# SBUF placement of the first norm's squares buffer in the prologue of a two-layer attention, pooling, Fourier and MoE kernel

A Trainium2 kernel in raw Bass, reviewed for correctness before it was run.

## The reference

~~~python
import math
import jax, jax.numpy as jnp
from jax import lax
import numpy as np
D_MODEL = 1024
BATCH = 1
SEQ = 256
DEPTH = 2
CTX_LEN = 256
GRID_W = 64
N_HEADS = 8
QK_NOPE = 64
QK_ROPE = 32
QK_DIM = QK_NOPE + QK_ROPE
V_DIM = 64
Q_LORA = 384
KV_LORA = 256
ROPE_BASE = 10000.0
Q_BLOCK = 128
ATTN_W = N_HEADS * V_DIM
ATTN_SCALE = QK_DIM ** -0.5
POOL_WINDOWS = (2, 4, 8, 16)
POOL_GROUPS = 4
POOL_GC = 128
POOL_W = POOL_GROUPS * POOL_GC
FFT_GROUPS = 4
FFT_GC = 128
FFT_W = FFT_GROUPS * FFT_GC
N_BRANCH = 3
OFF_Q = 0
OFF_KV = OFF_Q + Q_LORA
OFF_KR = OFF_KV + KV_LORA
OFF_POOL = OFF_KR + QK_ROPE
OFF_FFT = OFF_POOL + POOL_W
OFF_GATE = OFF_FFT + FFT_W
IN_COLS = OFF_GATE + N_BRANCH * D_MODEL
D_FF = 2816
N_EXPERTS = 8
TOP_K = 2
D_FF_EXPERT = 2816
N_DENSE = (DEPTH + 1) // 2
N_MOE = DEPTH // 2
EPS = 1e-6
kernel_name = "hybrid_mla_pool_fourier_moe_dit"
def rmsnorm(x, g):
    xf = x.astype(jnp.float32)
    y = xf * lax.rsqrt(jnp.mean(xf * xf, axis=-1, keepdims=True) + EPS)
    return (y * g.astype(jnp.float32)).astype(x.dtype)
def modulate(h, shift, scale):
    return h * (1 + scale) + shift
def axial_rope_tables(n_rows, dtype):
    rows = jnp.repeat(jnp.arange(n_rows, dtype=jnp.float32), GRID_W)
    cols = jnp.tile(jnp.arange(GRID_W, dtype=jnp.float32), n_rows)
    half = QK_ROPE // 2
    inv = ROPE_BASE ** (-jnp.arange(0, half, 2, dtype=jnp.float32) / half)
    ang = jnp.stack([rows[:, None] * inv, cols[:, None] * inv], axis=1)
    return jnp.cos(ang).astype(dtype), jnp.sin(ang).astype(dtype)
def apply_axial_rope(x, cos, sin):
    nf = QK_ROPE // 4
    shp = x.shape
    xr = x.reshape(*shp[:-1], 2, 2, nf)
    mid = (1,) * (x.ndim - 3)
    c = cos.reshape(cos.shape[0], *mid, 2, nf)
    s = sin.reshape(sin.shape[0], *mid, 2, nf)
    x1 = xr[..., 0, :]
    x2 = xr[..., 1, :]
    out = jnp.stack([x1 * c - x2 * s, x2 * c + x1 * s], axis=-2)
    return out.reshape(shp)
def mla_queries(pq, g_q, w_uq):
    q = jnp.einsum('blr,rhd->blhd', rmsnorm(pq, g_q), w_uq)
    return q[..., :QK_NOPE], q[..., QK_NOPE:]
def mla_keys_values(pkv, g_kv, w_ukv):
    kv = jnp.einsum('blr,rhd->blhd', rmsnorm(pkv, g_kv), w_ukv)
    return kv[..., :QK_NOPE], kv[..., QK_NOPE:]
def attend(q_nope, q_rope, k_nope, k_rope, v):
    s = (jnp.einsum('bqhd,bkhd->bhqk', q_nope, k_nope)
         + jnp.einsum('bqhr,bkr->bhqk', q_rope, k_rope))
    p = jax.nn.softmax(s.astype(jnp.float32) * ATTN_SCALE, axis=-1).astype(v.dtype)
    return jnp.einsum('bhqk,bkhd->bqhd', p, v)
def blocked_attend(q_nope, q_rope, k_nope, k_rope, v):
    B, L = q_nope.shape[:2]
    nb = L // Q_BLOCK
    def to_blocks(t):
        return t.reshape(B, nb, Q_BLOCK, *t.shape[2:]).swapaxes(0, 1)
    out = lax.map(lambda qs: attend(qs[0], qs[1], k_nope, k_rope, v),
                  (to_blocks(q_nope), to_blocks(q_rope)))
    return out.swapaxes(0, 1).reshape(B, L, N_HEADS, V_DIM)
def multiscale_pool(p, w_pool, s_pool):
    B, L, _ = p.shape
    pg = p.reshape(B, L, POOL_GROUPS, POOL_GC).astype(jnp.float32)
    cs = jnp.cumsum(pg, axis=1)
    cs = jnp.concatenate([jnp.zeros_like(cs[:, :1]), cs], axis=1)
    win = jnp.array(POOL_WINDOWS, dtype=jnp.int32)
    left = win // 2
    right = win - 1 - left
    t = jnp.arange(L, dtype=jnp.int32)[:, None]
    hi = jnp.minimum(t + right + 1, L)
    lo = jnp.maximum(t - left, 0)
    g = jnp.arange(POOL_GROUPS, dtype=jnp.int32)[None, :]
    window_sum = cs[:, hi, g, :] - cs[:, lo, g, :]
    mean = window_sum / (hi - lo).astype(jnp.float32)[None, :, :, None]
    mixed = (mean - pg).astype(p.dtype)
    y = jnp.einsum('blgc,gcd->blgd', mixed, w_pool)
    return y.reshape(B, L, POOL_W) * s_pool
def fourier_mix(f):
    B, L, _ = f.shape
    fg = f.reshape(B, L, FFT_GROUPS, FFT_GC).astype(jnp.float32)
    fr = jnp.fft.fft2(fg, axes=(1, 3), norm='ortho').real
    return fr.reshape(B, L, FFT_W).astype(f.dtype)
def gated_merge(attn_out, pooled, fourier, gate_pre, w_oa, w_ob, w_oc, w_out):
    B, L = attn_out.shape[:2]
    g = jax.nn.sigmoid(gate_pre).reshape(B, L, N_BRANCH, D_MODEL)
    y = (g[:, :, 0] * (attn_out.reshape(B, L, ATTN_W) @ w_oa)
         + g[:, :, 1] * (pooled @ w_ob)
         + g[:, :, 2] * (fourier @ w_oc))
    return y @ w_out
def token_mixer(h_lat, h_ctx, w_in, b_gate, g_q, w_uq, g_kv, w_ukv, w_pool, s_pool,
                w_oa, w_ob, w_oc, w_out, cos, sin, with_ctx_out):
    p_lat = h_lat @ w_in
    q_nope, q_rope = mla_queries(p_lat[..., OFF_Q:OFF_KV], g_q, w_uq)
    q_rope = apply_axial_rope(q_rope, cos, sin)
    k_nope_l, v_l = mla_keys_values(p_lat[..., OFF_KV:OFF_KR], g_kv, w_ukv)
    k_rope_l = apply_axial_rope(p_lat[..., OFF_KR:OFF_POOL], cos, sin)
    p_ctx_kv = h_ctx @ w_in[:, OFF_KV:OFF_POOL]
    k_nope_c, v_c = mla_keys_values(p_ctx_kv[..., :KV_LORA], g_kv, w_ukv)
    k_rope_c = p_ctx_kv[..., KV_LORA:]
    k_nope = jnp.concatenate([k_nope_c, k_nope_l], axis=1)
    k_rope = jnp.concatenate([k_rope_c, k_rope_l], axis=1)
    v = jnp.concatenate([v_c, v_l], axis=1)
    attn_l = blocked_attend(q_nope, q_rope, k_nope, k_rope, v)
    pool_l = multiscale_pool(p_lat[..., OFF_POOL:OFF_FFT], w_pool, s_pool)
    fft_l = fourier_mix(p_lat[..., OFF_FFT:OFF_GATE])
    out_lat = gated_merge(attn_l, pool_l, fft_l, p_lat[..., OFF_GATE:] + b_gate,
                          w_oa, w_ob, w_oc, w_out)
    if not with_ctx_out:
        return out_lat, None
    p_ctx_q = h_ctx @ w_in[:, OFF_Q:OFF_KV]
    p_ctx_rest = h_ctx @ w_in[:, OFF_POOL:]
    qc_nope, qc_rope = mla_queries(p_ctx_q, g_q, w_uq)
    attn_c = attend(qc_nope, qc_rope, k_nope_c, k_rope_c, v_c)
    pool_c = multiscale_pool(p_ctx_rest[..., :POOL_W], w_pool, s_pool)
    fft_c = fourier_mix(p_ctx_rest[..., POOL_W:POOL_W + FFT_W])
    out_ctx = gated_merge(attn_c, pool_c, fft_c, p_ctx_rest[..., POOL_W + FFT_W:] + b_gate,
                          w_oa, w_ob, w_oc, w_out)
    return out_lat, out_ctx
def swiglu(h, w1, w3, w2):
    return (jax.nn.silu(h @ w1) * (h @ w3)) @ w2
def moe_swiglu(h, w_router, b_router, w1, w3, w2):
    logits = (h @ w_router).astype(jnp.float32) + b_router.astype(jnp.float32)
    top_v, top_i = lax.top_k(logits, TOP_K)
    top_w = jax.nn.softmax(top_v, axis=-1)
    combine = jnp.sum(jax.nn.one_hot(top_i, N_EXPERTS, dtype=jnp.float32) * top_w[..., None],
                      axis=-2).astype(h.dtype)
    out = jnp.zeros_like(h)
    for e in range(N_EXPERTS):
        out = out + combine[..., e:e + 1] * swiglu(h, w1[e], w3[e], w2[e])
    return out
def setup_inputs(seed: int = 0) -> dict:
    key = jax.random.key(seed)
    ks = iter(jax.random.split(key, 40))
    D = D_MODEL
    def nrm(shape, scale):
        return jax.random.normal(next(ks), shape, jnp.float32) * scale
    def gain(shape):
        return 1.0 + nrm(shape, 0.02)
    return {
        'x': nrm((BATCH, SEQ, D), 1.0),
        'c': nrm((BATCH, D), 1.0),
        'ctx': nrm((BATCH, CTX_LEN, D), 1.0),
        'c_ctx': nrm((D,), 1.0),
        'w_mod': nrm((DEPTH, D, 6 * D), 0.5 * D ** -0.5),
        'b_mod': nrm((DEPTH, 6 * D), 0.02),
        'g_norm1': gain((DEPTH, D)),
        'w_in': nrm((DEPTH, D, IN_COLS), D ** -0.5),
        'b_gate': nrm((DEPTH, N_BRANCH * D), 0.02),
        'g_q': gain((DEPTH, Q_LORA)),
        'w_uq': nrm((DEPTH, Q_LORA, N_HEADS, QK_DIM), Q_LORA ** -0.5),
        'g_kv': gain((DEPTH, KV_LORA)),
        'w_ukv': nrm((DEPTH, KV_LORA, N_HEADS, QK_NOPE + V_DIM), KV_LORA ** -0.5),
        'w_pool': nrm((DEPTH, POOL_GROUPS, POOL_GC, POOL_GC), POOL_GC ** -0.5),
        's_pool': 1.0 + nrm((DEPTH, POOL_W), 0.1),
        'w_oa': nrm((DEPTH, ATTN_W, D), ATTN_W ** -0.5),
        'w_ob': nrm((DEPTH, POOL_W, D), POOL_W ** -0.5),
        'w_oc': nrm((DEPTH, FFT_W, D), FFT_W ** -0.5),
        'w_out': nrm((DEPTH, D, D), D ** -0.5),
        'g_norm2': gain((DEPTH, D)),
        'ffn_w1': nrm((N_DENSE, D, D_FF), D ** -0.5),
        'ffn_w3': nrm((N_DENSE, D, D_FF), D ** -0.5),
        'ffn_w2': nrm((N_DENSE, D_FF, D), D_FF ** -0.5),
        'moe_router': nrm((N_MOE, D, N_EXPERTS), D ** -0.5),
        'moe_bias': nrm((N_MOE, N_EXPERTS), 0.01),
        'moe_w1': nrm((N_MOE, N_EXPERTS, D, D_FF_EXPERT), D ** -0.5),
        'moe_w3': nrm((N_MOE, N_EXPERTS, D, D_FF_EXPERT), D ** -0.5),
        'moe_w2': nrm((N_MOE, N_EXPERTS, D_FF_EXPERT, D), D_FF_EXPERT ** -0.5),
        'g_final': gain((D,)),
    }
def reference(x, c, ctx, c_ctx, w_mod, b_mod, g_norm1, w_in, b_gate, g_q, w_uq, g_kv, w_ukv,
              w_pool, s_pool, w_oa, w_ob, w_oc, w_out, g_norm2, ffn_w1, ffn_w3, ffn_w2,
              moe_router, moe_bias, moe_w1, moe_w3, moe_w2, g_final):
    B, L, D = x.shape
    n_ctx = ctx.shape[1]
    rows = L // GRID_W
    cos, sin = axial_rope_tables(rows, x.dtype)
    xc = ctx
    cond_lat = jax.nn.silu(c)
    cond_ctx = jax.nn.silu(c_ctx)
    for layer in range(DEPTH):
        last = layer == DEPTH - 1
        mod_l = (cond_lat @ w_mod[layer] + b_mod[layer])[:, None, :]
        sh1, sc1, gt1, sh2, sc2, gt2 = jnp.split(mod_l, 6, axis=-1)
        n_mc = 2 if last else 6
        mod_c = cond_ctx @ w_mod[layer][:, :n_mc * D] + b_mod[layer][:n_mc * D]
        mods_c = jnp.split(mod_c, n_mc)
        h_l = modulate(rmsnorm(x, g_norm1[layer]), sh1, sc1)
        h_c = modulate(rmsnorm(xc, g_norm1[layer]), mods_c[0], mods_c[1])
        out_l, out_c = token_mixer(h_l, h_c, w_in[layer], b_gate[layer], g_q[layer], w_uq[layer],
                                   g_kv[layer], w_ukv[layer], w_pool[layer], s_pool[layer],
                                   w_oa[layer], w_ob[layer], w_oc[layer], w_out[layer],
                                   cos, sin, not last)
        x = x + gt1 * out_l
        if not last:
            xc = xc + mods_c[2] * out_c
        h_l = modulate(rmsnorm(x, g_norm2[layer]), sh2, sc2)
        if last:
            h = h_l
        else:
            h_c = modulate(rmsnorm(xc, g_norm2[layer]), mods_c[3], mods_c[4])
            h = jnp.concatenate([h_c, h_l], axis=1)
        if layer % 2 == 0:
            y = swiglu(h, ffn_w1[layer // 2], ffn_w3[layer // 2], ffn_w2[layer // 2])
        else:
            y = moe_swiglu(h, moe_router[layer // 2], moe_bias[layer // 2],
                           moe_w1[layer // 2], moe_w3[layer // 2], moe_w2[layer // 2])
        if last:
            x = x + gt2 * y
        else:
            x = x + gt2 * y[:, n_ctx:]
            xc = xc + mods_c[5] * y[:, :n_ctx]
    return rmsnorm(x, g_final)
_drawn_inputs = setup_inputs
def setup_inputs(seed=0):
    import zlib
    import numpy as np
    out = dict(_drawn_inputs(seed))
    spreads = {}
    factors = {'ctx': 3.38,
     'g_norm1': 5.706,
     'b_gate': 8.0,
     'g_q': 8.0,
     'g_kv': 8.0,
     'g_norm2': 3.626,
     'moe_bias': 3.604,
     'g_final': 2.732}
    for name, (base, spread) in spreads.items():
        noise = np.random.default_rng([zlib.crc32(name.encode()), seed]).standard_normal(out[name].shape)
        drawn = base * np.exp(spread * noise) if base else spread * noise
        out[name] = __import__('jax').numpy.asarray(drawn.astype(out[name].dtype))
    for name, factor in factors.items():
        out[name] = (out[name] * factor).astype(out[name].dtype)
    return out
~~~

## The kernel before

This version failed with a data race:

~~~text
RaceCondition: Single-core race (core 0)
WRITE(mw_b_111) without proper synchronization with prior op WRITE(sq_ends_113) which is DVE instruction #8, but this WRITE is only synchronized with DVE instructions through #0. The current op is SDMA packets on HWDGE queue of SP (qSPDynamicHW) engines 0,1,2,3,4,5,6,7,8,9,10,11,12,13,14,15 (#28 on engine 0).
Prior Instruction I-4757 : DVE TensorTensor wait:S[norm_add]>=2 out=[dt.float32@sq_ends_113_set:[[1536, 128], [1, 512]]] in=[dt.float32@sq_ends_113_set:[[1536, 128], [1, 512]], dt.float32@sq_ends_113_set+512:[[1536, 128], [1, 512]]] op=AluOpType.add  update:S[norm_add]++1
Current Instruction I-183 :  SP DMACopy out=[dt.float32@mw_b_111_set+7168:[[8192, 128], [1, 1024]]] in=[dt.float32@in_early_set+1966080:[[1024, 128], [1, 1024]]] queue=qSPDynamicHW mode=Copy oob_is_err=True cce_op=AluOpType.bypass single_packet=False ant_dge_precooked=True  update:S[early_in3]+=16
~~~

Parts that the change does not touch are left out, as marked.

~~~python
import concourse.bass as bass
from concourse import mybir
from concourse.alu_op_type import AluOpType as ALU
ACT = mybir.ActivationFunctionType
F32 = mybir.dt.float32
F32R = mybir.dt.float32r
I32 = mybir.dt.int32
U32 = mybir.dt.uint32
AX = mybir.AxisListType.X
P = 128
D = 1024
KD = D // P
SEQ = 256
T = 2 * SEQ
DEPTH = 2
HEADS = 8
NOPE = 64
ROPE = 32
QK = NOPE + ROPE
VD = 64
Q_LORA = 384
KV_LORA = 256
KQ = Q_LORA // P
KKV = KV_LORA // P
SCALE = float(QK) ** -0.5
GROUPS = 4
PAD = 8
PW = SEQ + 2 * PAD
BRANCH_W = 512
KB = BRANCH_W // P
BRANCHES = 3
FF = 2816
NF = FF // P
EXPERTS = 8
EPS = 1e-6
MODS = 6 * KD
SPLIT_BLOCKS = 16
DIRECT_BLOCKS = 8
STAGE = 11
SPLIT = 3
DIRECT = 3
DENSE_STAGE = 3
DENSE_SPLIT = 2
TILES = ["kv0", "kv1", "kr", "q0", "q1", "q2"] + [f"fft{g}" for g in range(GROUPS)] + [f"pool{g}" for g in range(GROUPS)]
NT = len(TILES)
MERGE = [(j, b) for j in range(KD) for b in (1, 2)] + [(j, 0) for j in range(KD)]
NM = len(MERGE)
BESIDE = 2 * KD
UP_FIRST = 12
DOWN = [list(range(UP_FIRST)), list(range(UP_FIRST, NF))]
USLOTS = UP_FIRST
CW = 256
CHUNKS = FF // CW
STEPS = ("ga", "gb", "w")
UNITS = len(STEPS) * CHUNKS
PAIR = 2
SLOTS = 128
LINE = 512
MOE_UNITS = EXPERTS * UNITS
assert UNITS % STAGE == 0 and UNITS % SPLIT == 0 and EXPERTS % PAIR == 0
SCATTER_AT = (1, 2)
GATHER_AT = (4, 6)
def split_stream():
    tiles = []
    for layer in range(DEPTH):
        tiles += [(("in", layer, j), KD) for j in range(NT)]
        tiles += [(("gate", layer, m), KD) for m in range(KD * BRANCHES)]
        tiles += [(("out", layer, j), KD) for j in range(KD)]
        if layer == 0:
            for half, ks in enumerate(DOWN):
                tiles += [((name, i), KD) for i in ks for name in ("upg", "upu")]
                tiles += [(("down", half, j), len(ks)) for j in range(KD)]
    return tiles
TOGETHER = [(("in", layer, 0), ("in", layer, 1)) for layer in range(DEPTH)] + [(("upg", 0), ("upu", 0))]
class Walk:
    def __init__(self):
        self.first, self.step, at, ends = {}, {}, 0, set()
        for key, n in split_stream():
            pair = [p for p in TOGETHER if key in p]
            step = 2 if pair else 1
            start = at - n + 1 if pair and key == pair[0][1] else at
            self.first[key], self.step[key] = start, step
            at += n
            last = start + step * (n - 1)
            ends.add(last)
            self.first[key + ("end",)] = last
        self.blocks = at
        self.units = at // SPLIT_BLOCKS
        assert at % SPLIT_BLOCKS == 0
        ends |= {SPLIT_BLOCKS * (u + 1) - 1 for u in range(self.units)}
        self.marks = sorted(ends)
        self.number = {b: n + 1 for n, b in enumerate(self.marks)}
    def block(self, key, k):
        return self.first[key] + self.step[key] * k
    def tile(self, *key):
        return self.number[self.first[key + ("end",)]]
    def unit(self, u):
        return self.number[SPLIT_BLOCKS * (u + 1) - 1]
    def units_up_to(self, *key):
        return self.first[key + ("end",)] // SPLIT_BLOCKS + 1
EARLY_MODS = 2 * KD
GC = 512
GT = GC // P
GROUP_UNITS = KD // 2
EARLY_GROUPS = EARLY_MODS // GT
EARLY_UNITS = EARLY_GROUPS * GROUP_UNITS
TILE_W = 32
MOD_TILES = [(0, j) for j in range(EARLY_MODS, MODS)] + [(1, j) for j in range(MODS)]
def mod_streams(layer, j):
    return (1,) if layer == 1 and j >= 2 * KD else (0, 1)
def mod_plan():
    plan = {("in", 0, j): n for j, n in enumerate((1, 1, 1, 1, 1, 1, 0, 0, 0, 0, 1, 0, 1, 0))}
    plan |= {("gate", 0, m): 1 + m % 2 for m in range(BESIDE, NM)}
    plan |= {("out", 0, j): 1 for j in range(4)}
    plan |= {("upu", i): 3 if 12 <= i < 18 else 2 for i in range(NF) if i != 4}
    plan |= {("down", 0, j): 1 for j in range(KD)}
    return plan
MOD_FLUSH = [("in", 0, NT - 1), ("out", 0, KD - 2), ("upu", 4), ("down", 1, 3)]
def flush_units(n):
    tiles = [key for key, _ in split_stream()]
    upto = tiles.index(MOD_FLUSH[n])
    return sum(mod_plan().get(key, 0) for key in tiles[:upto + 1])
def direct_stream():
    out = []
    for layer in range(DEPTH):
        out += [("pool", layer), ("v", layer), ("head", layer, 0)]
        for h in range(HEADS):
            if h % 2 == 1 and h + 1 < HEADS:
                out.append(("head", layer, (h + 1) // 2))
            out.append(("proj", layer, h))
        out += [("proj", layer, n) for n in range(HEADS, NM // 2)]
    return out
_ITEMS = HEADS * T // P
FIRST_LAYER = {
    "in_evac": NT - 1, "kr": 6, "zeros": 2, "lsq": KKV + KQ, "lss": KKV + KQ, "lvar": 2, "lstd": 2, "lrstd": 2, "lnorm": KKV + KQ,
    "fa_full": 2 * GROUPS, "fg": 2 * GROUPS, "fb_full": 2 * GROUPS, "br_c": 2 * GROUPS,
    "pads": 1, "win": sum(g + 3 for g in range(GROUPS)), "mixed": GROUPS, "pool_full": GROUPS, "br_b": GROUPS,
    "v_full": T // P, "v_sb": T // P, "qk_full": 3 * HEADS // 2, "qk_rows": 2 * HEADS, "q_rope": 3 * HEADS,
    "s_full": _ITEMS, "max": _ITEMS, "neg_max": _ITEMS, "prob": _ITEMS, "rden": _ITEMS, "pn": _ITEMS,
    "t_full": _ITEMS, "pT": _ITEMS, "pv": _ITEMS, "br_a": 2 * HEADS,
    "gate": KD * BRANCHES, "o_full": KD * BRANCHES, "o_used": KD * BRANCHES, "y_add": 2 * KD,
    "y_hi": KD, "y_lo": KD, "x_mix": KD,
}
_CHUNKS = EXPERTS * CHUNKS
FIRST_PASS = {
    "e_in": 16 * MOE_UNITS // STAGE, "e_hi_done": MOE_UNITS, "e_lo_done": MOE_UNITS, "e_used": MOE_UNITS,
    "et": _CHUNKS, "eu": _CHUNKS, "tr_full": _CHUNKS, "ehT_hi": _CHUNKS, "ehT_lo": _CHUNKS,
    "sel": 2 * EXPERTS, "ga_full": 2 * EXPERTS, "xrow": 2 * EXPERTS, "gt_full": 2 * EXPERTS, "xg_hi": 2 * EXPERTS, "xg_lo": 2 * EXPERTS,
    "st_full": EXPERTS, "selT": EXPERTS, "w_slot": EXPERTS,
    "y_hi_e": 2 * (EXPERTS - 1), "y_lo_e": 2 * (EXPERTS - 1), "sc_full": 4 * (EXPERTS - 1), "x_add": KD * (EXPERTS - 1),
}
def expert_steps(x):
    for c in range(CHUNKS):
        cc = x * CHUNKS + c
        for n, kind in enumerate(STEPS):
            if cc == 0 and kind == "w":
                continue
            yield (3 * cc - 1 + n if cc else n), cc, c, kind
def load_order(walk, direct_at):
    out, seen = [], set()
    def add(item):
        if item not in seen:
            seen.add(item)
            out.append(item)
    def tile(*key):
        for u in range(walk.first[key] // SPLIT_BLOCKS, walk.first[key + ("end",)] // SPLIT_BLOCKS + 1):
            add(("s", u))
    for layer in range(DEPTH):
        for j in range(NT):
            tile("in", layer, j)
        for m in range(2 * DENSE_SPLIT):
            tile("gate", layer, m)
        for key in [("pool", layer), ("v", layer), ("head", layer, 0)]:
            add(("d", direct_at[key]))
        for m in range(KD * BRANCHES):
            tile("gate", layer, m)
            if m % 4 == 2 and m < 2 * (HEADS - 1):
                add(("d", direct_at[("head", layer, m // 4 + 1)]))
            add(("d", direct_at[("proj", layer, m // 2)]))
        for j in range(KD):
            tile("out", layer, j)
        if layer == 0:
            for half, ks in enumerate(DOWN):
                for i in ks:
                    tile("upg", i)
                    tile("upu", i)
                for j in range(KD):
                    tile("down", half, j)
    assert len(out) == walk.units + len(direct_at)
    return out
def build(nc, A):
    walk = Walk()
    direct = direct_stream()
    direct_at = {key: n for n, key in enumerate(direct)}
    base = -(-nc.sbuf_base // LINE) * LINE
    end = nc.sbuf_usable_end
    class Region:
        def __init__(self, at):
            self.at = at
        def line(self):
            self.at = -(-self.at // LINE) * LINE
        def take(self, name, shape, dtype=F32):
            size = 4
            for n in shape[1:]:
                size *= n
            if size >= LINE:
                self.line()
            t = nc.alloc_sbuf_tensor_at(name, shape, dtype, offset=self.at)
            self.at = -(-(self.at + size) // 32) * 32
            assert self.at <= end, (name, self.at - end)
            return t
    fixed = Region(base)
    xT = fixed.take("xT", [P, KD, T])
    y_rows = Region(base).take("y_rows", [P, KD, T], F32R)
    ones = fixed.take("ones", [P, P])
    ident = fixed.take("ident", [P, P])
    iota = fixed.take("iota", [P, P])
    before = fixed.take("before", [P, P])
    cond_in = fixed.take("cond_in", [P, KD, 2])
    cond_t = fixed.take("cond_t", [P, KD, 2])
    cond = fixed.take("cond", [P, KD, 2])
    mod = fixed.take("mod", [P, DEPTH, 2, MODS])
    b_mod = fixed.take("b_mod", [P, DEPTH, MODS])
    gains = fixed.take("gains", [P, 2 * DEPTH + 1, KD])
    coef = fixed.take("coef", [P, 2 * DEPTH, 2, KD])
    b_gate = fixed.take("b_gate", [P, DEPTH, BRANCHES * KD])
    half_b = fixed.take("half_b", [P, DEPTH, BRANCHES * KD])
    s_pool = fixed.take("s_pool", [P, DEPTH, GROUPS])
    g_q = fixed.take("g_q", [P, DEPTH, KQ])
    g_kv = fixed.take("g_kv", [P, DEPTH, KKV])
    router = fixed.take("router", [P, KD, EXPERTS])
    r_bias = fixed.take("r_bias", [P, EXPERTS])
    stat = fixed.take("stat", [P, 4, 4])
    warm = fixed.take("warm", [P, 2])
    fixed.line()
    phase = fixed.at
    dense = Region(phase)
    stage = dense.take("stage", [P, DENSE_STAGE, SPLIT_BLOCKS * P])
    whi = dense.take("whi", [P, DENSE_SPLIT, SPLIT_BLOCKS, P], F32R)
    wlo = dense.take("wlo", [P, DENSE_SPLIT, SPLIT_BLOCKS, P], F32R)
    dw_at = dense.at
    dw = dense.take("dw", [P, DIRECT, DIRECT_BLOCKS, P])
    gw_at = dense.at
    gw = dense.take("gw", [P, 2, D])
    crow = dense.take("crow", [P, 2, D])
    aside = Region(gw_at)
    qT = aside.take("qT", [P, 2, T])
    prob = aside.take("prob", [P, 2, T])
    pT = aside.take("pT", [P, 2, T])
    v_a = aside.take("v_a", [P, 2, HEADS * VD])
    assert aside.at == dense.at
    rope = dense.take("rope", [P, T])
    tables_at = dense.at
    dft_c = dense.take("dft_c", [P, 2 * P])
    dft_l = dense.take("dft_l", [P, 2, 2, SEQ])
    inv_n = dense.take("inv_n", [P, GROUPS, SEQ])
    on_tables = Region(tables_at)
    gate = on_tables.take("gate", [P, T])
    gm = on_tables.take("gm", [P, T])
    on_tables.line()
    rt_at = on_tables.at
    rt = on_tables.take("rt", [P, T])
    assert on_tables.at <= dense.at
    mw_a = Region(dense.at).take("mw_a", [P, EARLY_UNITS // 2, 2, GC])
    h_hi = dense.take("h_hi", [P, KD, T], F32R)
    h_lo_at = dense.at
    h_lo = dense.take("h_lo", [P, KD, T], F32R)
    free = dense.at
    mixer = Region(free)
    br_at = mixer.at
    br = mixer.take("br", [P, BRANCHES, KB, T])
    fg = Region(free + KB * T * 4).take("fg", [P, 2, 2 * SEQ])
    pkv = mixer.take("pkv", [P, KKV, T])
    pq = mixer.take("pq", [P, KQ, T])
    kT = mixer.take("kT", [P, 2, T])
    mixer.line()
    early = Region(mixer.at)
    pf = mixer.take("pf", [P, GROUPS, T])
    pool_in_at = mixer.at + 96
    pool_in = mixer.take("pool_in", [P, GROUPS, 2, PW])
    win = mixer.take("win", [P, 2, 2, PW])
    mixed = br
    v_b = early.take("v_b", [P, 2, HEADS * VD])
    ym_lo = Region(early.at).take("ym_lo", [P, KD, T], F32R)
    yacc = early.take("yacc", [P, KD, T])
    ym_hi = Region(free + KB * T * 4).take("ym_hi", [P, KD, T], F32R)
    nr = Region(free)
    var = nr.take("var", [P, T // P])
    std = nr.take("std", [P, T // P])
    rstd = nr.take("rstd", [P, T // P])
    diag = nr.take("diag", [P, T // P, P])
    nt = nr.take("nt", [P, 2, T])
    hf = nr.take("hf", [P, KD, SEQ])
    sq_between = Region(h_lo_at).take("sq_between", [P, 3, T])
    sq_fin = Region(phase).take("sq_fin", [P, KD, SEQ])
    def squares(tag):
        return {"n1_0": sq_ends, "fin": sq_fin}.get(tag, sq_between)
    def square_slot(tag, k):
        if tag == "fin":
            return k
        return 0 if k == 0 else 1 + (k - 1) % 2
    mw_b = Region(nr.at).take("mw_b", [P, EARLY_UNITS // 2, 2, GC])
    m_rows = Region(end // LINE * LINE - EARLY_GROUPS * GC * 4).take("m_rows", [P, EARLY_GROUPS * GC])
    sq_ends = Region(end // LINE * LINE - EARLY_GROUPS * GC * 4 - 3 * T * 4).take("sq_ends", [P, 3, T])
    cond_32 = Region(rt_at).take("cond_32", [P, KD, TILE_W])
    pick = Region(rt_at + KD * TILE_W * 4).take("pick", [P, 2])
    lr = Region(free)
    lsq = lr.take("lsq", [P, 2, T])
    lstd = lr.take("lstd", [P, 2, T])
    ff = Region(free)
    u_hi = ff.take("u_hi", [P, USLOTS, T], F32R)
    u_lo = ff.take("u_lo", [P, USLOTS, T], F32R)
    ft = ff.take("ft", [P, 2, T])
    fu = ff.take("fu", [P, 2, T])
    ex = Region(phase)
    estage = ex.take("estage", [P, STAGE, 4 * 512])
    ehi = ex.take("ehi", [P, SPLIT, 4 * 512], F32R)
    elo = ex.take("elo", [P, SPLIT, 4 * 512], F32R)
    et = ex.take("et", [P, 2, CW])
    eu = ex.take("eu", [P, 2, CW])
    ehT_hi = ex.take("ehT_hi", [P, 2, 2, SLOTS], F32R)
    ehT_lo = ex.take("ehT_lo", [P, 2, 2, SLOTS], F32R)
    htok = Region(max(ex.at, nr.at))
    htok_hi = htok.take("htok_hi", [P, 2, D], F32R)
    htok_lo = htok.take("htok_lo", [P, 2, D], F32R)
    rt_logit = htok.take("rt_logit", [P, 2, EXPERTS])
    rt_top = htok.take("rt_top", [P, 2, 8])
    rt_index = htok.take("rt_index", [P, 2, 8], U32)
    rt_indexf = htok.take("rt_indexf", [P, 2, 8])
    rt_one = htok.take("rt_one", [P, 2, 2, EXPERTS])
    rt_w = htok.take("rt_w", [P, 2, 5])
    comb = htok.take("comb", [P, 2, 2 * EXPERTS])
    mask = htok.take("mask", [P, 2, EXPERTS])
    posm = htok.take("posm", [P, 2, 2, 2 * EXPERTS])
    most = htok.take("most", [P, 1])
    most_i = htok.take("most_i", [P, 1], I32)
    sel = htok.take("sel", [P, 2, SLOTS], F32R)
    selT = htok.take("selT", [P, 2, SEQ], F32R)
    xg_hi = htok.take("xg_hi", [P, 2, KD, SLOTS], F32R)
    xg_lo = htok.take("xg_lo", [P, 2, KD, SLOTS], F32R)
    w_slot = htok.take("w_slot", [P, 2])
    xrow = htok.take("xrow", [P, D])
    nr.line()
    o_fin = nc.alloc_sbuf_tensor_at("o_fin", [P, KD, SEQ], F32, offset=nr.at)
    junk = {
        "in": Region(br_at + 2 * KB * T * 4).take("junk_in", [P, D]),
        "gate": Region(rt_at).take("junk_gate", [P, D]),
        "upu": Region(dw_at).take("junk_ffn", [P, D]),
    }
    junk["out"], junk["down"] = junk["gate"], junk["upu"]
    ps = [nc.alloc_psum_tensor(f"ps{b}", [P, 512], F32) for b in range(8)]
    def hslot(k, n):
        slots = KD * SEQ // n
        return hf[:, :, :].rearrange("p k t -> p (k t)")[:, (k % slots) * n:(k % slots) * n + n]
    sems = {}
    def S(name):
        if name not in sems:
            sems[name] = nc.alloc_semaphore(name)
        return sems[name]
    def direct_used(n):
        kind, layer, *rest = direct[n]
        if kind == "pool":
            return S("pool_full"), earlier("pool_full", layer) + GROUPS
        if kind == "v":
            return S("v_full"), earlier("v_full", layer) + T // P
        if kind == "head":
            return S("qk_full"), qk_full(layer, "q", 2 * rest[0] + 1)
        return S("o_full"), earlier("o_full", layer) + 2 * (rest[0] + 1)
    def c0(layer):
        return 0 if layer == 0 else SEQ
    def streams(layer):
        return (0, 1) if layer == 0 else (1,)
    def tile_c0(layer, j):
        return 0 if TILES[j] in ("kv0", "kv1", "kr") else c0(layer)
    def items(layer):
        tiles = range(4) if layer == 0 else (2, 3)
        return [(h, q, SEQ if q < 2 else T) for h in range(HEADS) for q in tiles]
    def qk_full(layer, what, h):
        return earlier("qk_full", layer) + 3 * (h // 2) + (2 if what == "k" else 1 + 2 * (h % 2))
    def qk_rows(layer, what, h):
        return earlier("qk_rows", layer) + 4 * (h // 2) + (2 + h % 2 if what == "k" else 1 + 3 * (h % 2))
    def head_at(h):
        return (0, 64, QK) if h % 2 == 0 else (64, 0, P)
    def v_rows(t):
        return (v_a, v_b)[t // 2][:, t % 2, :]
    def halves(layer, n):
        per = 2 * BESIDE // len(items(layer))
        return [divmod(i, 2) for i in range(per * n, per * (n + 1))]
    norms = [("n1_0", 0), ("n2_0", 0), ("n1_1", 0), ("n2_1", SEQ), ("fin", SEQ)]
    def earlier(name, layer):
        return FIRST_LAYER[name] if layer else 0
    def passed(name, p):
        return FIRST_PASS[name] * p
    def bank(tag):
        return ps[0 if tag == "fin" else 6]
    def one_of(t, e, n):
        return t[:, n:n + 1] if isinstance(e, int) else t[:, bass.ds(e + n, 1)]
    def nth(tag):
        return [t for t, _ in norms].index(tag)
    def summed(tag):
        return 1 + nth(tag)
    def added(tag, k):
        return (KD - 2) * nth(tag) + k
    EARLY_CONSTS = 6
    TABLES = 8
    FLUSH_TILES = [EARLY_MODS] + [EARLY_MODS + flush_units(i) for i in range(3)]
    assert FLUSH_TILES[0] >= 2 * KD and FLUSH_TILES[1] >= 3 * KD and FLUSH_TILES[2] >= 5 * KD and FLUSH_TILES[3] == MODS
    assert EARLY_MODS + flush_units(3) == DEPTH * MODS
    ctx_block = nc.Block()
    block = ctx_block.__enter__()
    @block.sync
    def _(sp):
        of_norm = [(ones, A["ones"]), (ident, A["ident"])]
        small = [
            (b_mod, A["b_mod"]), (gains, A["gains"]),
            (b_gate, A["b_gate"]), (s_pool, A["s_pool"]), (g_q, A["g_q"]), (g_kv, A["g_kv"]),
        ]
        tables = [
            (rope, A["rope"]), (dft_c, A["dft_c"]), (dft_l, A["dft_l"]), (inv_n, A["inv_n"]),
            (router, A["router"]), (r_bias, A["r_bias"]), (iota, A["iota"]), (before, A["before"]),
        ]
        assert len(small) == EARLY_CONSTS and len(tables) == TABLES
        def load_small(t, a):
            full = tuple(slice(None) for _ in t.shape)
            return sp.dma_start(t[full], a)
        load_small(cond_in, A["cond"]).then_inc(S("cond_in"), 16)
        for k in range(0, KD, 2):
            sp.dma_start(xT[:, k:k + 2, :], A["x"][:, k:k + 2, :]).then_inc(S(f"x_in{k // 4}"), 16)
        for t, a in of_norm:
            load_small(t, a).then_inc(S("ones_in"), 16)
        def early(u):
            return (mw_a, mw_b)[u // (EARLY_UNITS // 2)][:, u % (EARLY_UNITS // 2), :, :]
        for u in range(EARLY_UNITS):
            sp.dma_start(early(u), A["early"][u]).then_inc(S(f"early_in{u // GROUP_UNITS}"), 16)
            if u == EARLY_UNITS - GROUP_UNITS - 1:
                for t, a in small:
                    load_small(t, a).then_inc(S("consts"), 16)
        sp.dma_start(gw[:, :, :], A["cond_rows"]).then_inc(S("cond_rows1"), 16)
        def load_direct(n):
            if n >= DIRECT:
                s, v = direct_used(n - DIRECT)
                sp.wait_ge(s, v)
            sp.dma_start(dw[:, n % DIRECT, :, :], A["direct"][n]).then_inc(S(f"direct_in{n % DIRECT}"), 16)
        def load_split(u):
            if u >= DENSE_STAGE:
                sp.wait_ge(S("lo_done"), u - DENSE_STAGE + 1)
            sp.dma_start(stage[:, u % DENSE_STAGE, :], A["split"][u]).then_inc(S(f"split_in{u % DENSE_STAGE}"), 16)
        for at, (kind, n) in enumerate(load_order(walk, direct_at)):
            if at == 3:
                for t, a in tables:
                    load_small(t, a).then_inc(S("tables"), 16)
            if kind == "s" and n == walk.first[("in", 1, 0)] // SPLIT_BLOCKS:
                sp.wait_ge(S("y_hi"), KD)
                for t, a in tables[1:4]:
                    load_small(t, a).then_inc(S("tables_again"), 16)
            if kind == "d":
                load_direct(n)
            else:
                load_split(n)
        def experts(p):
            def load(v0, w, at):
                sp.wait_ge(S("e_lo_done"), passed("e_lo_done", p) + v0 + (w + 1))
                sp.dma_start(estage[:, w % STAGE, :], at).then_inc(S(f"e_in{w % STAGE}"), 16)
            with sp.Fori(0, EXPERTS // PAIR) as e2:
                v0 = e2 * (PAIR * UNITS)
                for w in range(PAIR * UNITS):
                    load(v0, w, A["moe"][bass.ds(v0 + w, 1)].rearrange("a p n -> p (a n)"))
        experts(0)
        sp.wait_ge(S("most_ready"), 1)
        most_r = sp.value_load(most_i[0:1, 0:1], min_val=0, max_val=SEQ)
        with sp.If(most_r > SLOTS):
            experts(1)
        for name, count, k in (("out_d", 2, 2), ("out_a", 2, 0), ("out_d", 4, 6), ("out_a", 4, 4)):
            sp.wait_ge(S(name), count)
            sp.dma_start(A["out"][:, k:k + 2, :], o_fin[:, k:k + 2, :]).then_inc(S("out_written"), 16)
        sp.wait_ge(S("out_written"), 16 * 4)
    @block.scalar
    def _(act):
        split_at = [0]
        def split_hi(upto):
            while split_at[0] < min(upto, walk.units):
                u = split_at[0]
                act.wait_ge(S(f"split_in{u % DENSE_STAGE}"), 16 * (u // DENSE_STAGE + 1))
                if u >= DENSE_SPLIT:
                    act.wait_ge(S("walked"), walk.unit(u - DENSE_SPLIT))
                act.activation(whi[:, u % DENSE_SPLIT, :, :], stage[:, u % DENSE_STAGE, :].rearrange("p (b c) -> p b c", c=P), ACT.Copy)\
                    .then_inc(S("hi_done"), 1)
                split_at[0] += 1
        def square(tag, first, k):
            if tag == "n1_0":
                if k % 4 == 0:
                    act.wait_ge(S(f"x_in{k // 4}"), 16 * 2)
            elif tag == "fin":
                act.wait_ge(S("fn_add"), k + 1)
            elif tag == "n1_1":
                act.wait_ge(S("x_ffn"), KD + k + 1)
            else:
                act.wait_ge(S("x_mix"), KD * int(tag[3]) + k + 1)
            if k >= 3 and tag != "fin":
                act.wait_ge(S("norm_add"), added(tag, k - 2))
            act.activation(squares(tag)[:, square_slot(tag, k), 0:T - first], xT[:, k, first:T], ACT.Square).then_inc(S("norm_sq"), 1)
        def root(tag, first):
            n = T - first
            act.wait_ge(S("norm_var"), nth(tag) + 1)
# ... lines 505 to 539 left out
        for layer in range(DEPTH):
            lc = c0(layer)
            if layer == 0:
                for k in range(KD):
                    square("n1_0", 0, k)
                root("n1_0", 0)
                for g in range(EARLY_GROUPS):
                    act.wait_ge(S("mod_rows"), g + 1)
                    act.activation(m_rows[:, g * GC:(g + 1) * GC], ps[2 + g][:, :], ACT.Copy).then_inc(S("m_rows"), 1)
                split_hi(1)
                row_tanh(1)
                split_hi(DENSE_SPLIT)
            norm(f"n1_{layer}", 0)
            for j, name in enumerate(TILES):
# ... lines 554 to 557 left out
                act.wait_ge(S("walked"), walk.tile("in", layer, j))
# ... lines 559 to 625 left out
            def gate_tanh(m):
                split_hi(walk.units_up_to("gate", layer, m) + 1)
                j, b = MERGE[m]
                act.wait_ge(S("walked"), walk.tile("gate", layer, m))
# ... lines 630 to 667 left out
            if layer == 0:
                def hidden_hi(i):
                    act.wait_ge(S("fu"), i + 1)
                    if i >= USLOTS:
                        act.wait_ge(S("walked"), walk.tile("down", 0, KD - 1))
                    act.activation(u_hi[:, i % USLOTS, :], fu[:, i % 2, :], ACT.Copy).then_inc(S("u_hi"), 1)
                for half, ks in enumerate(DOWN):
                    for i in ks:
                        split_hi(walk.units_up_to("upu", i) + 1)
                        act.wait_ge(S("walked"), walk.tile("upg", i))
# ... lines 678 to 779 left out
    def _(dve):
# ... lines 781 to 884 left out
        dve.tensor_scalar(half_b[:, :, :], b_gate[:, :, :], 0.5, None, ALU.mult).then_inc(S("half_b"), 1)
        dve.wait_ge(S("mod_turned"), EARLY_GROUPS)
        turned_mods()
        dve.wait_ge(S("mods"), 2)
        coefs(0, 0)
        split_lo(1)
        for layer in range(DEPTH):
# ... lines 892 to 895 left out
            for j, name in enumerate(TILES):
                split_lo(walk.units_up_to("in", layer, j) + 1)
                if name == "kr":
                    dve.wait_ge(S("walked"), walk.tile("in", layer, j))
# ... lines 900 to 1026 left out
            for j in range(KD):
# ... lines 1028 to 1030 left out
                dve.wait_ge(S("walked"), walk.tile("out", layer, j))
# ... lines 1032 to 1046 left out
            if layer == 0:
                for half, ks in enumerate(DOWN):
                    for i in ks:
                        split_lo(walk.units_up_to("upu", i) + 1)
                        dve.wait_ge(S("ft"), i + 1)
                        dve.wait_ge(S("walked"), walk.tile("upu", i))
# ... lines 1053 to 1062 left out
                    for j in range(KD):
# ... lines 1064 to 1066 left out
                        dve.wait_ge(S("walked"), walk.tile("down", half, j))
# ... lines 1068 to 1206 left out
    def _(pool):
# ... lines 1208 to 1213 left out
        for layer in range(DEPTH):
            s0 = streams(layer)[0]
            lc = c0(layer)
            if layer == 0:
                pool.wait_ge(S(f"early_in{EARLY_GROUPS - 1}"), 16 * GROUP_UNITS)
                pool.wait_ge(S("crow"), 1)
                load_mods(0, before_windows)
# ... lines 1221 to 1255 left out
    def _(pe):
        at = [0]
        def block_passes(out, key, k, rhs_hi, rhs_lo, first, last):
            b = at[0]
            assert walk.block(key, k) == b
            u, i = divmod(b, SPLIT_BLOCKS)
            if i == 0:
                pe.wait_ge(S("lo_done"), u + 1)
# ... lines 1264 to 1285 left out
        def early_turn(g):
# ... lines 1287 to 1289 left out
            ins.then_inc(S("mod_turned"), 1)
        def sum_squares(tag, first, k, begin, end):
            tiles = (T - first) // P
            for t in range(tiles):
                ins = pe.matmul(bank(tag)[:, t:t + 1], squares(tag)[:, square_slot(tag, k), t * P:(t + 1) * P], ones[:, 0:1],
                                start=(begin and t == 0), stop=(end and t == tiles - 1))
            return ins
        def added_squares(tag, first):
# ... lines 1298 to 1309 left out
        everywhere("n1_0", 0)
        for g in range(1, EARLY_GROUPS):
            early_rows(g)
            early_turn(g - 1)
        early_turn(EARLY_GROUPS - 1)
        for layer in range(DEPTH):
            lc = c0(layer)
# ... lines 1317 to 1702 left out
def _constants():
# ... lines 1704 to 1728 left out
    out = {
        "ones": np.ones((P, P)), "ident": np.eye(P), "iota": np.tile(np.arange(P), (P, 1)),
# ... lines 1731 to 1733 left out
def layout(i):
# ... lines 1735 to 1773 left out
    split = np.concatenate(split, axis=0)
    split = split.reshape(-1, SPLIT_BLOCKS, P, P).transpose(0, 2, 1, 3).reshape(-1, P, SPLIT_BLOCKS * P)
    direct = []
    for key in direct_stream():
# ... lines 1778 to 1799 left out
        direct.append(unit)
    early = [i["w_mod"][0][:, g * GC:(g + 1) * GC].reshape(GROUP_UNITS, 2, P, GC).transpose(0, 2, 1, 3) for g in range(EARLY_GROUPS)]
    turned = [i["w_mod"][layer][:, j * P:(j + 1) * P].T for layer, j in MOD_TILES]
    up = np.stack([i["moe_w1"][0], i["moe_w3"][0]], axis=0)
# ... lines 1804 to 1824 left out
def kernel(**inputs):
# ... lines 1826 to 1830 left out
    aps = {k: nc.dram_tensor(f"in_{k}", v.shape, mybir.dt.from_np(v.dtype), kind="ExternalInput").ap() for k, v in arrays.items()}
    aps["out"] = nc.dram_tensor("out_x", (P, KD, SEQ), F32, kind="ExternalOutput").ap()
# ... lines 1833 to 1837 left out
~~~

## The change

The squares of the first norm need three [P, T] slots while the early modulation weights stream into `mw_a` and `mw_b`. The change takes `sq_ends` away from the top of SBUF, where the last unit of `mw_b` reaches it, and lays it over the second slot of `wlo`. That slot stays idle until the second split unit is rounded, well after the first norm has been summed. No extra SBUF is needed.

~~~diff
--- before.py
+++ after.py
@@ -237,8 +237,9 @@
     dense = Region(phase)
     stage = dense.take("stage", [P, DENSE_STAGE, SPLIT_BLOCKS * P])
     whi = dense.take("whi", [P, DENSE_SPLIT, SPLIT_BLOCKS, P], F32R)
     wlo = dense.take("wlo", [P, DENSE_SPLIT, SPLIT_BLOCKS, P], F32R)
+    wlo_last = dense.at - SPLIT_BLOCKS * P * 4
     dw_at = dense.at
     dw = dense.take("dw", [P, DIRECT, DIRECT_BLOCKS, P])
     gw_at = dense.at
     gw = dense.take("gw", [P, 2, D])
@@ -300,9 +301,9 @@
             return k
         return 0 if k == 0 else 1 + (k - 1) % 2
     mw_b = Region(nr.at).take("mw_b", [P, EARLY_UNITS // 2, 2, GC])
     m_rows = Region(end // LINE * LINE - EARLY_GROUPS * GC * 4).take("m_rows", [P, EARLY_GROUPS * GC])
-    sq_ends = Region(end // LINE * LINE - EARLY_GROUPS * GC * 4 - 3 * T * 4).take("sq_ends", [P, 3, T])
+    sq_ends = Region(wlo_last).take("sq_ends", [P, 3, T])
     cond_32 = Region(rt_at).take("cond_32", [P, KD, TILE_W])
     pick = Region(rt_at + KD * TILE_W * 4).take("pick", [P, 2])
     lr = Region(free)
     lsq = lr.take("lsq", [P, 2, T])
~~~

## The check

The check is the build for the chip, then a run in the instruction-level simulator with its race detector on. The run must end, and the outputs must be finite and agree with the reference within bounds. The ways it can end:

A. it passes
B. a data race: two accesses to the same memory (SBUF, PSUM or DRAM) that nothing orders, a PSUM bank conflict among them
C. a semaphore race: a wait that different increments can meet, or an increment or clear that is not ordered with a wait and can change what the wait sees
D. deadlock or hang: instructions wait on each other for ever, whether the build finds the cycle, the simulator stops, or the run times out
E. NaN or inf turns up in an output or on the way
F. wrong values: finite, but they differ from the reference by more than the check allows
G. a read of memory that was never written or still holds another tile's data, or an access out of bounds
H. the build refuses the kernel: no space, an operand or instruction that the hardware rules do not allow, or a check of the builder such as low-precision accumulation
I. the chip stops the program with an error

## The review, before the run

Offsets are in bytes per partition, relative to `phase`.

**The moved buffer.** `stage` takes 24576, `whi` 16384 and `wlo` 16384, so `wlo` ends at 57344. `wlo_last` is 49152, the start of `wlo[:, 1]`. `sq_ends` is 3·512·4 = 6144 and fits the 8192-byte slot. `sq_fin`, `mw_a`, `gw`, `dw` and every `junk` buffer lie elsewhere.

The first rival is the `wlo` write for unit 1.
- That write needs `whi` unit 1, so it should follow `hi_done` >= 2.
- ACT raises that in `split_hi(DENSE_SPLIT)`, after `root("n1_0", 0)`, which waits `norm_var`.
- `norm_var` should follow PE's sum over the squares.

The squares are therefore dead before the slot is rewritten. Unit 1 rewrites all 16 blocks, so no stale float32 remains under the float32r view.

**Slot reuse inside the norm.** k = 3..7 wait `norm_add` >= k-2. Slot 1 is written for k = 1, 3, 5, 7, each time after the add that read it. Safe.

**The old race.** `mw_b` covers 144896 to 177664. It no longer meets `sq_ends`. `m_rows` must start at about 181760 or later, because `win` ends at 190208 and must fit below `end`. Closed.

**`junk["in"]` over `mw_b`.** It covers 146432 to 150528. DVE first waits `mod_turned` >= `EARLY_GROUPS`, so PE has finished its early work. Safe.

**Tables against `cond_32` and `pick`.** This place deserves the least trust.
- `tables_at` is 88064. `dft_c` covers 88064–89088, `dft_l` 89088–93184 and `inv_n` 93184–97280.
- `gate` and `gm` put `rt_at` at 92160. `cond_32` is 8·32·4 = 1024, so it covers 92160–93184, exactly `dft_l[:, 1, 1, :]`.
- `pick` starts at 93184, the first bytes of `inv_n`.

By shape and name, `cond_32` is the 32-column condition operand of `early_rows`, and `pick` folds `m_rows` in `early_turn`. That code is elided, but both must be live before the tables land, because layer 0 needs intact DFT tables afterwards.

SP must therefore wait for the early PE work before it issues the tables. Its visible code holds no such wait:
- The loads of `cond_in`, `xT`, the constants, the early units and `cond_rows` wait for nothing.
- `load_split` waits only `if u >= DENSE_STAGE`, and `DENSE_STAGE` is 3.
- `load_order` begins s0 (tiles 0 and 1, paired), s1 (2, 3), s2 (4, 5), s3. Entries 0, 1 and 2 are u = 0, 1, 2, all without a wait.
- `if at == 3` then issues all eight tables before `load_split(3)` reaches `lo_done` >= 1.

With two stage slots, u = 2 would have waited `lo_done` >= 1. DVE raises that after its `mod_turned` wait, which would protect the tables. With three slots that wait falls one entry too late.

Queue order behind the early units does not help. The Trainium skill's DMA page says semaphore waits happen on the issuing sequencer before dispatch. SP's first wait comes after the tables, so these DMAs carry no knowledge of DVE, ACT, Pool or PE. The earlier report says the same of a prior SP DMA: synchronized with DVE only "through #0". That report fired at early unit 15, ahead of the tables in the queue, so this conflict was hidden.

The expected report is WRITE(`dft_l`) against a prior write or read of `cond_32`, or `inv_n` against `pick`.

**Other checks.** The layer 1 reload `tables_again` waits `y_hi` >= `KD`. `tables` receives 8 increments of 16. The move changes no semaphore count, so it adds no hang. No dtype or shape changes, so the build should accept it. Numerics are untouched.

Chances: A 6%, B 87%, C 1%, D 1%, E 1%, F 1%, G 2%, H 1%, I 0%.

Forecast: B.

## The result

The version failed with a data race.

~~~text
RaceCondition: Single-core race (core 0)
WRITE(dft_l_83) without proper synchronization with prior op WRITE(cond_32_114) which is DVE instruction #3, but this WRITE is only synchronized with DVE instructions through #0. The current op is SDMA packets on HWDGE queue of SP (qSPDynamicHW) engines 0,1,2,3,4,5,6,7,8,9,10,11,12,13,14,15 (#35 on engine 0).
Prior Instruction I-4745 : DVE Memset wait:S[cond]>=2 out=[dt.float32@cond_32_114_set:[[256, 128], [1, 256]]] mode=Const constant=0  update:S[cond]++1
Current Instruction I-190 :  SP DMACopy out=[dt.float32@dft_l_83_set:[[1024, 128], [1, 1024]]] in=[dt.float32@in_dft_l_set:[[1024, 128], [1, 1024]]] queue=qSPDynamicHW mode=Copy oob_is_err=True cce_op=AluOpType.bypass single_packet=False ant_dge_precooked=True  update:S[tables]+=16
~~~

## The repair

A later version passed the same check. Against the failing version:

~~~diff
--- before.py
+++ after.py
@@ -297,20 +297,20 @@
     def squares(tag):
         return {"n1_0": sq_ends, "fin": sq_fin}.get(tag, sq_between)
     def square_slot(tag, k):
         if tag == "fin":
             return k
         return 0 if k == 0 else 1 + (k - 1) % 2
     mw_b = Region(nr.at).take("mw_b", [P, EARLY_UNITS // 2, 2, GC])
     m_rows = Region(end // LINE * LINE - EARLY_GROUPS * GC * 4).take("m_rows", [P, EARLY_GROUPS * GC])
     sq_ends = Region(wlo_last).take("sq_ends", [P, 3, T])
-    cond_32 = Region(rt_at).take("cond_32", [P, KD, TILE_W])
-    pick = Region(rt_at + KD * TILE_W * 4).take("pick", [P, 2])
+    cond_32 = Region(wlo_last + 3 * T * 4).take("cond_32", [P, KD, TILE_W])
+    pick = Region(wlo_last + 3 * T * 4 + KD * TILE_W * 4).take("pick", [P, 2])
     lr = Region(free)
     lsq = lr.take("lsq", [P, 2, T])
     lstd = lr.take("lstd", [P, 2, T])
     ff = Region(free)
     u_hi = ff.take("u_hi", [P, USLOTS, T], F32R)
     u_lo = ff.take("u_lo", [P, USLOTS, T], F32R)
     ft = ff.take("ft", [P, 2, T])
     fu = ff.take("fu", [P, 2, T])
     ex = Region(phase)
~~~

## Why

**The fault.** Two buffers of the first modulation step lie inside the region that the constant tables are loaded into, and nothing makes the table loads wait. The lines are `cond_32 = Region(rt_at).take("cond_32", [P, KD, TILE_W])`, the `pick` line after it, and the unguarded `if at == 3:` loop on SP.

**The overlap**, in bytes per partition from `phase`:
- `stage` 24576, `whi` 16384, `wlo` 16384, `dw` 12288, `gw` 8192, `crow` 8192 and `rope` 2048 sum to 88064, which is `tables_at`.
- `dft_c` covers 88064–89088, `dft_l` 89088–93184 and `inv_n` 93184–97280.
- `gate` and `gm` start at `tables_at` and take 2048 each, so `rt_at` is 92160.
- `cond_32` is 8·32·4 = 1024 bytes and covers 92160–93184, the last quarter of `dft_l`. `pick` starts at 93184, where `inv_n` starts.

**The missing order.** Up to the tables, SP's code contains no wait that takes effect. `load_split` waits only `if u >= DENSE_STAGE`, with `DENSE_STAGE` 3. Tiles 0 and 1 share unit 0, tiles 2 and 3 unit 1, tiles 4 and 5 unit 2, and tile 6 opens unit 3. Entries 0 to 2 of `load_order` are therefore units 0, 1 and 2. At entry 3 the tables are issued first, and only then does `load_split(3)` wait for `lo_done`.

The message agrees by count. Before `dft_l`, SP issues `cond_in` (1), `xT` (4), `ones` and `ident` (2), early units (16), small constants (6), `cond_rows` (1), split units (3), `rope` and `dft_c` (2). That makes 35, so `dft_l` is #35 counted from zero. The prior operation is DVE's memset of all 256 columns of `cond_32`. SP has seen DVE "through #0", and the memset is DVE instruction #3.

**What the change did.** It removed the race it was aimed at. That one was reported at #28, which the same count gives as early unit 15, the last unit of `mw_b`. The `cond_32` and table lines are untouched by the change. The earlier report stopped seven DMAs before `dft_l`, so it could not show this conflict.

**The repair.** The two changed lines move `cond_32` to `wlo_last + 3 * T * 4`, which is 55296–56320, and `pick` to 56320. Both sit in the second `wlo` slot behind `sq_ends`, and the slot ends at 57344. The tables no longer share a byte with either buffer, so SP needs no wait for them.

The new neighbour is the `wlo` write of split unit 1. DVE runs `dve.wait_ge(S("mod_turned"), EARLY_GROUPS)` before `split_lo(1)`, and `split_lo(1)` covers unit 0 only. Unit 1 comes with `split_lo(walk.units_up_to("in", layer, j) + 1)`. PE raises `mod_turned` in `early_turn`, the last one after its other early work. Readers of `cond_32` and `pick` in that work are therefore finished before the slot is rewritten. This is a cure: the conflicting accesses no longer overlap, and the new sharing has a real order.

**Not settled.** The message shows only `dft_l` against `cond_32`. Whether `inv_n` against `pick` would also be reported was not run; the arithmetic says they overlap and the same wait is missing. The bodies of `early_rows` and `early_turn` are left out, so the readers are inferred from shape and name. An SP wait on `mod_turned` before the tables might also order the accesses, at the cost of delaying the loads; not run.

## On a chip

It could do harm: a table load that lands before PE has read `cond_32` would corrupt the modulations, and a memset that lands after the load would zero a quarter of `dft_l`, in both cases giving wrong values. Nothing shown says the timing on a chip would actually reach that; the loads ahead in the queue make it less likely but order nothing. This rests on the code and on the Trainium skill's big-picture architecture page, which calls unsynchronised concurrent access to the same memory a real hazard.

## The review in hindsight

The review chose the right letter and named the very pair in the report, `dft_l` against `cond_32`. Two steps decided it. The first was to compute the addresses of buffers the change did not touch: "`cond_32` is 8·32·4 = 1024, so it covers 92160–93184, exactly `dft_l[:, 1, 1, :]`".

The second was to walk SP's stream for its first effective wait: "`if u >= DENSE_STAGE`" lets units 0 to 2 through, and the tables at entry 3 come before the wait of unit 3. It also refused queue position as an order, using the earlier report's "through #0".

It closed the moved `sq_ends` correctly as well; the repair keeps that line and passed. It left open whether the prior access would be a write or a read, and the report settled that as the memset.

## What to carry to other kernels

When one race is fixed by moving a buffer, list every other buffer placed by hand over memory that the same DMA stream fills, and compute the byte ranges; a detector that stops at its first race hides the later ones in the queue. For each overlap, find the waits the issuing engine really executes before that DMA and check whether one of them covers the earlier access. A wait guarded by a slot count, such as `if u >= DENSE_STAGE`, protects nothing issued before the ring first reuses a slot.
